# A change to a kernel

A Trainium2 kernel in raw Bass. Each change is traced through the code before it is run; then its result is given, and at the end why.

## The inputs

From the reference program:

~~~python
D_MODEL = 1024
BATCH = 1
SEQ = 128
DEPTH = 1
DEC_BATCH = 1
DEC_SEQ = 512
PAST_LEN = 128
GRID_W = 64
GLA_HEADS = 4
GLA_DK = D_MODEL // 16
GLA_DV = D_MODEL // 8
GLA_WIDTH = GLA_HEADS * GLA_DV
GATE_RANK = 16
GATE_NORM = 16.0
CHUNK = 64
POOL_WINDOWS = (2, 4, 8, 16)
POOL_GROUPS = 4
POOL_WIDTH = D_MODEL // 2
POOL_GC = POOL_WIDTH // POOL_GROUPS
MIX_WIDTH = GLA_WIDTH + POOL_WIDTH
N_EXPERTS = 16
CAPACITY_FACTOR = 2
D_FF_EXPERT = ((8 * D_MODEL // 3 + 127) // 128) * 128
SPLITS = (GLA_HEADS * GLA_DK, GLA_HEADS * GLA_DK, GLA_WIDTH, GLA_WIDTH, GATE_RANK, GATE_RANK, POOL_WIDTH)
IN_COLS = sum(SPLITS)
EPS = 1e-6
kernel_name = "hybrid_gla_pool_ecmoe_diffusion_step"
_drawn_inputs = setup_inputs
def setup_inputs(seed: int = 0) -> dict:
    key = jax.random.key(seed)
    ks = jax.random.split(key, 24)
    f32 = jnp.float32
    D = D_MODEL
    nrm = lambda k, shape, s: jax.random.normal(k, shape, f32) * s
    st_shape = (DEC_BATCH, DEPTH, GLA_HEADS, GLA_DK, GLA_DV)
    return {
        "x_prompt": nrm(ks[0], (BATCH, SEQ, D), 1.0),
        "x_sample": nrm(ks[1], (DEC_BATCH, DEC_SEQ, D), 1.0),
        "state_gla_fwd": nrm(ks[2], st_shape, 1.0),
        "state_gla_bwd": nrm(ks[3], st_shape, 1.0),
        "c": nrm(ks[4], (DEC_BATCH, D), 1.0),
        "c_ctx": nrm(ks[5], (D,), 1.0),
        "norm_mix_g": 1.0 + nrm(ks[6], (DEPTH, D), 0.02),
        "w_ada": nrm(ks[7], (DEPTH, D, 6 * D), 0.5 * D ** -0.5),
        "b_ada": nrm(ks[8], (DEPTH, 6 * D), 0.02),
        "w_in": nrm(ks[9], (DEPTH, D, IN_COLS), D ** -0.5),
        "w_a_up_f": nrm(ks[10], (DEPTH, GATE_RANK, GLA_HEADS * GLA_DK), GATE_RANK ** -0.5),
        "b_a_f": nrm(ks[11], (DEPTH, GLA_HEADS * GLA_DK), 0.1),
        "w_a_up_b": nrm(ks[12], (DEPTH, GATE_RANK, GLA_HEADS * GLA_DK), GATE_RANK ** -0.5),
        "b_a_b": nrm(ks[13], (DEPTH, GLA_HEADS * GLA_DK), 0.1),
        "gla_norm_g": 1.0 + nrm(ks[14], (DEPTH, GLA_DV), 0.02),
        "w_pool": nrm(ks[15], (DEPTH, POOL_GROUPS, POOL_GC, POOL_GC), POOL_GC ** -0.5),
        "pool_scale": 1.0 + nrm(ks[16], (DEPTH, POOL_WIDTH), 0.1),
        "w_out": nrm(ks[17], (DEPTH, MIX_WIDTH, D), MIX_WIDTH ** -0.5),
        "norm_ffn_g": 1.0 + nrm(ks[18], (DEPTH, D), 0.02),
        "w_router": nrm(ks[19], (DEPTH, D, N_EXPERTS), D ** -0.5),
        "w_e_gate": nrm(ks[20], (DEPTH, N_EXPERTS, D, D_FF_EXPERT), D ** -0.5),
        "w_e_up": nrm(ks[21], (DEPTH, N_EXPERTS, D, D_FF_EXPERT), D ** -0.5),
        "w_e_down": nrm(ks[22], (DEPTH, N_EXPERTS, D_FF_EXPERT, D), D_FF_EXPERT ** -0.5),
        "final_norm_g": 1.0 + nrm(ks[23], (D,), 0.02),
    }
def setup_inputs(seed=0):
    import zlib
    import numpy as np
    out = dict(_drawn_inputs(seed))
    spreads = {}
    factors = {'state_gla_fwd': 8.0,
     'state_gla_bwd': 8.0,
     'gla_norm_g': 8.0,
     'norm_ffn_g': 8.0,
     'final_norm_g': 2.905}
    for name, (base, spread) in spreads.items():
        noise = np.random.default_rng([zlib.crc32(name.encode()), seed]).standard_normal(out[name].shape)
        drawn = base * np.exp(spread * noise) if base else spread * noise
        out[name] = __import__('jax').numpy.asarray(drawn.astype(out[name].dtype))
    for name, factor in factors.items():
        out[name] = (out[name] * factor).astype(out[name].dtype)
    return out
~~~

## The kernel

This version passes the check below. Parts that the changes do not touch are left out, as marked.

~~~python
from contextlib import ExitStack
import concourse.bass as bass
from concourse import mybir
F32 = mybir.dt.float32
F32R = mybir.dt.float32r
U32 = mybir.dt.uint32
ALU = mybir.AluOpType
ACT = mybir.ActivationFunctionType
AX_X = mybir.AxisListType.X
P = 128
D = 1024
KD = D // P
L_LAT, L_CTX = 512, 128
T_LAT = L_LAT // P
TILES = T_LAT + 1
NTOK = L_LAT + L_CTX
LAT, CTX = 0, 1
HEADS, DK, DV, CHUNK = 4, 64, 128, 64
# ... lines 19 to 22 left out
EXPERTS = 16
# ... lines 24 to 35 left out
CH, DC = D // P, PHASE // P
RING, EXP_UNIT = 12, 3 * D
EXP_UNITS = 24
ADA_FIRST = 4
ADA_BLOCKS = 6 * D // 512
# ... lines 41 to 64 left out
    if n < FRONT:
        return FRONT_SLOTS[n]
    if ADA0 + PRE_RING <= n < WOUT0:
        return SPLIT_SLOTS[LATE_PLACES[n - ADA0 - PRE_RING]]
    return (n - (FRONT if n < WOUT0 else WOUT0 - (ADA0 - FRONT))) % PRE_RING
def pre_loads(slot, n):
    return sum(pre_slot(q) == slot for q in range(n))
def split_user(slot):
    return [n for n in range(ADA0) if PRE[n][0] == "win" and pre_split(n) == SPLIT_SLOTS.index(slot) % SPLIT][-1]
def pre_last(slot):
    return [q for q in range(NPRE) if pre_slot(q) == slot][-1]
def split_count(n):
    return n - WIN0 if n < ADA0 else WIN_UNITS + n - WOUT0 + 1
def pre_split(n):
    if n < ADA0:
        return (split_count(n) - 1) % SPLIT
    return n - WOUT0
# ... lines 82 to 87 stand in the diff
def expert_units():
    order = [(kind, 0, q) for kind in ("gate", "up") for q in range(CH)]
    return order + [("down", ph, q) for ph in range(PHASES) for q in range(4)]
BODY = expert_units()
assert len(BODY) == EXP_UNITS and EXP_UNITS % RING == 0
def parts_in(kind, q):
    return range(3 * q, min(3 * q + 3, DC)) if kind == "down" else range(q, q + 1)
HALVES = [(ph, t) for ph in range(PHASES) for t in range(ROW_TILES)]
TABLE_BANKS = (3, 5, 1, 4)
GATE_BANKS, UP_BANKS, DOWN_BANKS = (0, 3, 1, 2, 4, 5), (6, 7, 0, 3, 1, 2), (4, 5)
def state_slot(t, c, direction, start):
    first = (0, 9)[direction] if t < T_LAT else (18, 21)[direction]
    n = (2 * t if t < T_LAT else 0) + c
    return first + (n + (direction == 1) if start else n + (direction == 0))
def build(nc, x_prompt, x_sample, state_fwd, state_bwd, c, c_ctx, norm_mix_g, w_ada, b_ada, w_in,
          w_a_up_f, b_a_f, w_a_up_b, b_a_b, gla_norm_g, w_pool, pool_scale, w_out, norm_ffn_g,
          w_router, w_e_gate, w_e_up, w_e_down, final_norm_g, consts, pos, y_prompt, y_sample,
          out_fwd, out_bwd):
    ctx = ExitStack()
    with ctx:
        base = (nc.sbuf_base + 63) // 64 * 64
        KB = 1024
        RAW = base
        HT = RAW + PRE_RING * UNIT * 4
        ST = HT + 40 * KB
        SPL = RAW + RAW_SLOTS * UNIT * 4
        DR = SPL + 2 * SPLIT * UNIT * 4
        EX = DR + 40 * KB
        L0 = RAW + RING * EXP_UNIT * 4
        assert L0 == DR + 8 * KB
        def at(name, shape, dt, offset):
            return nc.alloc_sbuf_tensor_at(name, shape, dt, offset=offset)
# ... lines 120 to 132 left out
        junk2 = keep("junk2", [P, D])
# ... lines 134 to 145 left out
        rstd = keep("rstd", [P, 20])
# ... lines 147 to 155 left out
        wza_both = at("wza_both", [P, KD, SLOTS], F32R, late + 2 * KB)
        wza_hi = at("wza_hi", [P, KD, SLOTS], F32R, late + 2 * KB + KD * SLOTS * 4)
        gate_a = at("gate_a", [P, 2, D], F32, late)
        gfab = at("gfab", [P, 512], F32, late + 8 * KB)
        gfc = at("gfc", [P, 256], F32, late + 10 * KB)
        x_all = at("x_all", [P, TILES, D], F32, ST)
        zaT = at("zaT", [4 * RANK + 1, NTOK], F32, ST + 20 * KB)
        vecs = at("vecs", [V_ROWS, P], F32, ST + 23 * KB)
        lt = at("lt", [P, TILES, 512], F32, ST)
        S = at("S", [P, 24, HP, DV], F32, ST)
        x2 = at("x2", [P, TILES, D], F32, ST)
        xn = at("xn", [P, TILES, D], F32, DR)
        ada_f = [at(f"ada_f{q}", [P, UNIT], F32, SPL + (q % 2 * SPLIT + q // 2) * UNIT * 4) for q in range(4)]
        ada_l = [at(f"ada_l{q}", [P, UNIT], F32, SPL + q * UNIT * 4) for q in range(2 * SPLIT)]
        pos_col = at("pos_col", [P, 512], F32, SPL + 40 * KB)
        pos_row = at("pos_row", [8, 512], F32, SPL + 42 * KB)
        pos_sel = at("pos_sel", [8, 8, GRID_W], F32, SPL + 44 * KB)
        w0_hi = at("w0_hi", [P, UNIT], F32R, DR)
        w0_lo = at("w0_lo", [P, UNIT], F32R, DR + 8 * KB)
        junk = at("junk", [P, D], F32, late + 8 * KB)
        hT = at("hT", [P, KD, NTOK], F32, DR + 20 * KB)
# ... lines 177 to 180 left out
        attn = at("attn", [P, TILES, HEADS, P], F32, HT + 20 * KB)
        passing = [[at(f"{name}{s}", [P, 4, P], F32, HT + (10 + 20 * s + 2 * n) * KB) for s in range(2)]
                   for n, name in enumerate(("eb", "enb", "kint", "kstT", "kst"))]
        eb, enb, kint, kstT, kst = passing
        on = at("on", [P, TILES, HEADS, P], F32, HT + 10 * KB)
        pT = at("pT", [P, 4, NTOK], F32, HT + 30 * KB)
        ojunk = at("ojunk", [P, P], F32, EX + K_POOL * 4 + 2 * KB)
        mrows = at("mrows", [48, P], F32, EX + K_POOL * 4 + 2560)
        wtmp = at("wtmp", [P, 512], F32, EX + K_POOL * 4)
        xn2 = at("xn2", [P, TILES, D], F32, HT)
        xT = at("xT", [P, KD, P], F32, HT + 20 * KB)
        w_hix = at("w_hix", [P, UNIT], F32R, HT + 24 * KB)
        w_lox = at("w_lox", [P, UNIT], F32R, HT + 32 * KB)
        wrtS = at("wrtS", [P, 2, KD, EXPERTS], F32, wza_at)
        xg = at("xg", [P, ROW_TILES, 256], F32, L0)
        xe = at("xe", [P, ROW_TILES, CH, TOK], F32, L0 + 3 * KB)
        sg = at("sg", [P, len(HALVES), GCOLS], F32, L0 + 6144)
# ... lines 198 to 204 stand in the diff
        pr = at("pr", [P, TILES, EXPERTS], F32, tk)
        prm = at("prm", [P, TILES], F32, tk + 320)
        prs = at("prs", [P, TILES], F32, tk + 352)
        gv = at("gv", [EXPERTS, SLOTS], F32, tk + 384)
        gi = at("gi", [EXPERTS, SLOTS], U32, tk + 704)
        gif = at("gif", [EXPERTS, SLOTS], F32, tk + 1024)
        idxG = at("idxG", [P, EXPERTS * 3], U32, tk + 1344)
        idxS = at("idxS", [P, EXPERTS * 2], U32, tk + 1536)
        gateW = at("gateW", [P, EXPERTS * 2], F32, tk + 1664)
        idx_g = at("idx_g", [P, 3], U32, tk + 1792)
        idx_s = at("idx_s", [P, 2], U32, tk + 1824)
        gate_cur = at("gate_cur", [P, 2], F32, tk + 1856)
        brow = at("brow", [2, EXPERTS], F32, tk + 1888)
        qtab = at("qtab", [EXPERTS, 4], F32, tk + 1952)
        spare = at("spare", [EXPERTS, TOK - CAP_CTX], F32, tk + 1984)
        rowsG = at("rowsG", [EXPERTS, 3, P], F32, EX + K_COLS * 4)
# ... lines 221 to 223 left out
        own = at("own", [P, TILES, P], F32, EX + K_COLS * 4 + 1024)
        idx_f = at("idx_f", [P, 2], F32, EX + K_COLS * 4 + 3584)
        acc_sb = at("acc_sb", [P, TILES, D], F32, RAW)
        fin_g = at("fin_g", [P, D], F32, RAW + 20 * KB)
        fjunk = at("fjunk", [P, D], F32, RAW + 2 * EXP_UNIT * 4)
        ident = const[:, K_ID:K_ID + P]
# ... lines 230 to 233 left out
        psum = ctx.enter_context(nc.psum_tensor("bank", [P, 8, 512], F32))
        bank = [psum[:, n, :] for n in range(8)]
        def last_bank(t):
            b = (0, 2, 6, 4, 0)[t]
            return psum[:, b:b + 2, :].rearrange("p b n -> p (b n)")
# ... lines 239 to 258 left out
            b = bank[(0, 1, 2)[t // 2] if par == 0 else (3, 4, 7)[t // 2]]
            return b[:, t % 2 * 256:t % 2 * 256 + 256].rearrange("p (h v) -> p h v", h=HP)
        xs_dram = nc.dram_tensor("xs_dram", (NTOK, D), F32).ap()
        xn2_dram = nc.dram_tensor("xn2_dram", (NTOK, D), F32).ap()
        acc_dram = nc.dram_tensor("acc_dram", (NTOK + TOK - CAP_CTX, D), F32).ap()
        rows_dram = nc.dram_tensor("rows_dram", (3, 2, D), F32).ap()
        def sem(name):
            return ctx.enter_context(nc.semaphore(name))
        vec_in, id_in, const_in, pos_in, w0_in = map(sem, ("vec_in", "id_in", "const_in", "pos_in", "w0_in"))
        pos_set, pos_ps, x_row, ada_used, scaled, w0_h, w0_l = map(sem, ("pos_set", "pos_ps", "x_row", "ada_used", "scaled", "w0_h", "w0_l"))
        tile_in = [sem(f"tile_in{t}") for t in range(TILES)]
        small_in, up_in, state_in, xs_out, x_back, fin_in = map(sem, ("small_in", "up_in", "state_in", "xs_out", "x_back", "fin_in"))
        raw_full = [sem(f"raw_full{n}") for n in range(RING)]
        ring_full = raw_full
        xg_in = [sem(f"xg_in{t}") for t in range(ROW_TILES)]
        acc_out, xn2_out, scattered, out_done, mod_in, q_set = map(sem, (
            "acc_out", "xn2_out", "scattered", "out_done", "mod_in", "q_set"))
# ... lines 276 to 282 stand in the diff
        mod_row, mod_ps, mod_done, gate_ps, gate_out, gate_in, gatef_sb = map(sem, ("mod_row", "mod_ps", "mod_done", "gate_ps", "gate_out", "gate_in", "gatef_sb"))
        xT_ps, hl_done, hc_done, h_hi, h_lo = map(sem, ("xT_ps", "hl_done", "hc_done", "h_hi", "h_lo"))
        wza_h, wza_l, za_ps, za_sb = map(sem, ("wza_h", "wza_l", "za_ps", "za_sb"))
        la_ps, la_abs, la_exp, la_min, la_ln, la_done = map(sem, ("la_ps", "la_abs", "la_exp", "la_min", "la_ln", "la_done"))
        win_ps, evac_act, evac_dve = map(sem, ("win_ps", "evac_act", "evac_dve"))
        g_s1, g_exp, g_kst, g_attn, g_kstT, g_mask, g_kcopy, g_kv, g_kvs = map(sem, (
            "g_s1", "g_exp", "g_kst", "g_attn", "g_kstT", "g_mask", "g_kcopy", "g_kv", "g_kvs"))
        scan_done, o_ps, o_sq, o_rt, o_n = map(sem, ("scan_done", "o_ps", "o_sq", "o_rt", "o_n"))
        p_ps, p_sb, m_ps, m_hi, m_lo = map(sem, ("p_ps", "p_sb", "m_ps", "m_hi", "m_lo"))
        wo_ps, wo_ev, x2_sq, x2_rt, x2_n = map(sem, ("wo_ps", "wo_ev", "x2_sq", "x2_rt", "x2_n"))
        xt_ps, xt_act, xt_dve, lg_ps, wrt_set, brow_ps, brow_set = map(sem, (
            "xt_ps", "xt_act", "xt_dve", "lg_ps", "wrt_set", "brow_ps", "brow_set"))
        r_sub, r_exp, r_pr, r_prT = map(sem, ("r_sub", "r_exp", "r_pr", "r_prT"))
        ada_in = [sem(f"ada_in{q}") for q in range(4)]
        gate_bias, x2_rc = map(sem, ("gate_bias", "x2_rc"))
        primed = sem("primed")
        topk, idx_ps, idx_sb = map(sem, ("topk", "idx_ps", "idx_sb"))
        xe_t, xe_m, xe_done = map(sem, ("xe_t", "xe_m", "xe_done"))
        silu_done, hid_done, hT_done, y_done, gate_set = map(sem, ("silu_done", "hid_done", "hT_done", "y_done", "gate_set"))
        y_free = sem("y_free")
        xn2_ctx = sem("xn2_ctx")
        gate_half, up_half = map(sem, ("gate_half", "up_half"))
        f_sq, f_rt, f_done, f_add, own_ps, own_set = map(sem, ("f_sq", "f_rt", "f_done", "f_add", "own_ps", "own_set"))
# ... lines 306 to 316 left out
        def expert_source(e, first, kind, ph, q):
            rows_ = slice(parts_in(kind, q)[0], parts_in(kind, q)[-1] + 1)
# ... lines 319 to 322 left out
        def ring_unit(j):
            kind, _, q = BODY[j]
            n, w = len(parts_in(kind, q)), D if kind == "down" else FF
# ... lines 326 to 339 left out
        def _(sp):
# ... lines 341 to 348 left out
            for n in LOADS:
                if n == NPRE - 1:
                    sp.wait_ge(g_s1, TILES)
                    for h in range(2):
                        sp.dma_start(gfab[64 * h:64 * h + 64, :], b_ada[0:1, 5 * D + 512 * h:5 * D + 512 * h + 512].broadcast_to([64, 512])).then_inc(gate_bias, 16)
                    for q in range(4):
                        sp.dma_start(gfc[32 * q:32 * q + 32, :], b_ada[0:1, 5 * D + 256 * q:5 * D + 256 * q + 256].broadcast_to([32, 256])).then_inc(gate_bias, 16)
# ... lines 356 to 400 left out
            for t in range(TILES):
                load(acc_sb[:, t, :], acc_dram[t * P:(t + 1) * P, :], tile_in[t])
            sp.dma_start(fin_g[:, :], final_norm_g.unsqueeze(0).broadcast_to([P, D])).then_inc(fin_in, 16)
            for t in range(TILES):
                sp.wait_ge(f_done, t + 1)
                dst = y_sample[0, t * P:(t + 1) * P, :] if t < T_LAT else y_prompt[0]
                load(dst, acc_sb[:, t, :], out_done)
            sp.wait_ge(out_done, 16 * TILES)
        @block.gpsimd
        def _(pool):
# ... lines 411 to 451 left out
            for st in range(2):
                pool.dma_start(gate_a[:, st, :], rows_dram[0, st:st + 1, :].broadcast_to([P, D])).then_inc(gate_in, 16)
# ... lines 454 to 463 left out
            for t in range(TILES):
                tok = slice(t * P, (t + 1) * P)
                pool.wait_ge(wo_ev, 2 * t + 2)
                pool.dma_start(acc_dram[tok, :], x2[:, t, :]).then_inc(acc_out, 16)
                if t == 0:
                    pool.dma_start(acc_dram[NTOK:, :], x2[0:TOK - CAP_CTX, t, :]).then_inc(acc_out, 16)
                pool.wait_ge(x2_n, t + 1)
                pool.dma_start(xn2_dram[tok, :], xn2[:, t, :]).then_inc(xn2_out if t < T_LAT else xn2_ctx, 16)
            pool.wait_ge(xn2_out, 16 * T_LAT)
            def gather(t, idx):
                nc.gpsimd.indirect_dma_start(
                    out=xg[:, t, :], out_offset=None, in_=xn2_dram.rearrange("t (q n) -> (t q) n", q=4),
                    in_offset=bass.IndirectOffsetOnAxis(ap=idx, axis=0)).then_inc(xg_in[t], 16)
            pool.wait_ge(unit_used, NSPLIT)
            pool.wait_ge(idx_sb, 1)
            gather(0, idxG[:, 0:1])
            pool.wait_ge(idx_sb, 2)
            gather(1, idxG[:, 1:2])
            pool.wait_ge(idx_sb, 3)
# ... lines 483 to 489 stand in the diff
            for q in range(4):
                step(nc.gpsimd.memset(iota[32 * q:32 * q + 32, 1, 0:1], float(q)))
            w = 1
            while w < P:
                for a in range(2):
                    step(nc.gpsimd.tensor_scalar(iota[:, a, w:2 * w], iota[:, a, 0:w], float(2 * w * (a + 1)), None, ALU.add))
                w *= 2
            for t in range(TILES):
                a = t // T_LAT
                nc.gpsimd.tensor_scalar(own[:, t, :], iota[:, a, :], float(t * P * 2 * (a + 1)), idx_f[:, a:a + 1], ALU.add, ALU.is_equal).then_inc(own_set, 1)
            steps0 = n[0]
            def rows_of(i):
                for t in range(ROW_TILES):
                    pool.wait_ge(xg_in[t], 16 * i + 16)
                pool.wait_ge(xe_t, 3 * i + 3)
                nc.gpsimd.tensor_copy(idx_g[:, :], idxG[:, bass.ds(3 * i + 3, 3)]).then_inc(pool_step, 1)
# ... lines 506 to 511 left out
                pool.wait_ge(y_done, 2 * i + 4)
                pool.sem_inc(pool_turn, 1)
                for a, y in ((0, yab), (1, yc)):
# ... lines 515 to 526 left out
        def _(act):
            n = [0]
            def tokens(t):
                rows_ = slice(t * P, (t + 1) * P)
# ... lines 531 to 550 left out
            act.dma_start(pos_col[:, :], pos[0:P, 512:D]).then_inc(pos_in, 16)
# ... lines 552 to 558 left out
            step(nc.scalar.activation(rstd[:, TILES:TILES + 1], eps[:, :], ACT.Sqrt))
            def square(t):
                act.wait_ge(*((x_pos, t + 1) if t < T_LAT else (tile_in[t], 16)))
                nc.scalar.activation(junk[:, :], x_all[:, t, :], ACT.Square, accum_out=ss[:, t:t + 1]).then_inc(x_sq, 1)
                act.wait_ge(x_sq, t + 1)
                nc.scalar.activation(rstd[:, t:t + 1], ss[:, t:t + 1], ACT.Sqrt, bias=eps[:, :], scale=1.0 / D).then_inc(x_rt, 1)
# ... lines 565 to 668 left out
            def o_squares(tiles):
                act.wait_ge(o_ps, tiles[-1] + 1)
                for t in tiles:
                    for h in range(HEADS):
                        nc.scalar.activation(ojunk[:, :], o_bank(t, h % 2)[:, h // 2, :], ACT.Square,
                                             accum_out=ss[:, t * HEADS + h:t * HEADS + h + 1]).then_inc(o_sq, 1)
                        act.wait_ge(o_sq, t * HEADS + h + 1)
                cols = slice(tiles[0] * HEADS, tiles[-1] * HEADS + HEADS)
                nc.scalar.activation(rstd[:, cols], ss[:, cols], ACT.Sqrt, bias=eps[:, :], scale=1.0 / DV).then_inc(o_rt, 1)
# ... lines 678 to 688 left out
            def square_row(t):
                act.wait_ge(wo_ev, 2 * t + 2)
                nc.scalar.activation(junk2[:, :], x2[:, t, :], ACT.Square, accum_out=ss[:, t:t + 1]).then_inc(x2_sq, 1)
                act.wait_ge(x2_sq, t + 1)
                nc.scalar.activation(rstd[:, t:t + 1], ss[:, t:t + 1], ACT.Sqrt, bias=eps[:, :], scale=1.0 / D).then_inc(x2_rt, 1)
# ... lines 694 to 709 left out
            nc.scalar.activation(rstd[:, TILES:TILES + 1], eps[:, :], ACT.Sqrt).then_inc(primed, 1)
            square_row(T_LAT)
            act.wait_ge(x2_rc, 1)
            nc.scalar.activation(xn2[:, T_LAT, :], x2[:, T_LAT, :], ACT.Copy, scale=rstd[:, T_LAT:TILES]).then_inc(x2_n, 1)
            turned_row(T_LAT, 0)
            turned_row(T_LAT, 1)
            exps(T_LAT)
            def silu(k, i):
                if k < len(HALVES) - 1:
                    act.wait_ge(gate_half, 5 * i + k + 1)
                else:
                    act.wait_ge(unit_used, unit(CH - 1, i) + 1)
                act.wait_ge(hT_done, 6 * i + k + 1)
                nc.scalar.activation(sg[:, k, :], bank[GATE_BANKS[k]][:, 0:GCOLS], ACT.Silu).then_inc(silu_done, 1)
            with act.Fori(0, EXPERTS) as i:
                for k in range(len(HALVES)):
                    silu(k, i)
# ... lines 727 to 737 stand in the diff
        @block.vector
        def _(dve):
            n = [0]
            def step(ins):
                n[0] += 1
                ins.then_inc(dve_step, 1)
                dve.wait_ge(dve_step, n[0])
            def part(ins):
                n[0] += 1
                ins.then_inc(dve_step, 1)
            def fence():
                dve.wait_ge(dve_step, n[0])
            def low(u):
                dve.wait_ge(hi_done, split_count(u))
                hi, lo = (w_hi[:, pre_split(u), :], w_lo[:, pre_split(u), :]) if pre_split(u) < SPLIT else (w_hix[:, :], w_lox[:, :])
                nc.vector.tensor_tensor(lo, raw[:, pre_slot(u), :], hi, ALU.subtract).then_inc(lo_done, 1)
            def place(t):
# ... lines 755 to 758 left out
                nc.vector.tensor_tensor(x_all[:, t, 512:D], x_all[:, t, 512:D], pos_col[:, :], ALU.add).then_inc(x_pos, 1)
            def norm(t):
                dve.wait_ge(x_rt, t + 1)
                step(nc.vector.reciprocal(rstd[:, t:t + 1], rstd[:, t:t + 1]))
                nc.vector.tensor_scalar(xn[:, t, :], x_all[:, t, :], rstd[:, t:t + 1], None, ALU.mult).then_inc(x_norm, 1)
# ... lines 764 to 776 left out
            nc.vector.tensor_copy(pos_sel[:, :, :], ident[0:8, 0:8].unsqueeze(2).broadcast_to([8, 8, GRID_W])).then_inc(pos_set, 1)
            nc.vector.reduce_sum(parts_of[:, :], ident.rearrange("p (j r) -> p r j", j=4)[:, 0:2, :], AX_X).then_inc(parts_set, 1)
            def scale_rows(half):
                ks = slice(4 * half, 4 * half + 4)
                dve.wait_ge(mod_done, 2 * half + 2)
                gm = vecT[:, V_GMIX + 4 * half:V_GMIX + 4 * half + 4].unsqueeze(2).broadcast_to([P, 4, 2])
                nc.vector.scalar_tensor_tensor(out=scaleA[:, ks, :], in0=modT[:, 8 + 4 * half:12 + 4 * half, :], scalar=1.0, in1=gm, op0=ALU.add, op1=ALU.mult).then_inc(
                    scaled if half == 0 else mod_done, 1)
                if half == 0:
# ... lines 786 to 788 left out
            def modulated(k):
                for s, lo, hi, done in ((LAT, 0, L_LAT, hl_done), (CTX, L_LAT, NTOK, hc_done)):
                    nc.vector.tensor_scalar(hT[:, k, lo:hi], hT[:, k, lo:hi], scaleA[:, k, s:s + 1],
                                            modT[:, k, s:s + 1], ALU.mult, ALU.add).then_inc(done, 1)
# ... lines 793 to 860 left out
            def gla_decays(t):
# ... lines 862 to 871 left out
                for a in range(2):
                    end = ebs[:, a].rearrange("p h (c t) -> p h c t", c=2)[:, :, :, CHUNK - 1 if a == 0 else 0]
                    part(nc.vector.tensor_copy(dec[:, t, a], end))
                    part(nc.vector.scalar_tensor_tensor(out=qds[:, a], in0=qk[:, 0], scalar=DK ** -0.5, in1=ebs[:, a], op0=ALU.mult, op1=ALU.mult))
                    part(nc.vector.tensor_tensor(kis[:, a], qk[:, 1], ens[:, a], ALU.mult))
                fence()
                for a in range(2):
                    ins = nc.vector.tensor_tensor(kss[:, a].rearrange("p h (c t) -> p (h c) t", c=2),
                                                  kis[:, a].rearrange("p h (c t) -> p (h c) t", c=2),
                                                  dec[:, t, a].rearrange("p h c -> p (h c)").unsqueeze(2).broadcast_to([P, 4, CHUNK]), ALU.mult)
# ... lines 882 to 885 left out
            def scores(t):
# ... lines 887 to 889 left out
                for par in range(2):
                    part(nc.vector.tensor_tensor(scratch[par], bank[4 + par][:, :].rearrange("p (a h t) -> p a h t", a=2, h=HP), masks, ALU.mult))
# ... lines 892 to 900 left out
            def scan(t, ch, direction, signal=None):
                a, b = state_slot(t, ch, direction, True), state_slot(t, ch, direction, False)
                for hp in range(HP):
                    ins = nc.vector.scalar_tensor_tensor(out=S[:, b, hp, :], in0=S[:, a, hp, :], scalar=dec[:, t, direction, hp, ch:ch + 1],
                                                         in1=S[:, b, hp, :], op0=ALU.mult, op1=ALU.add)
# ... lines 906 to 929 left out
            nc.vector.scalar_tensor_tensor(out=scaleF[:, :, :], in0=modT[:, 32:40, :], scalar=1.0, in1=gf, op0=ALU.add, op1=ALU.mult).then_inc(mod_done, 1)
# ... lines 931 to 943 left out
            def mix_low(blocks, ctx_bank, done, unit_between=None):
                for q, (m, b) in enumerate(blocks):
                    dve.wait_ge(m_hi, done + q + 1)
                    nc.vector.scalar_tensor_tensor(out=mix[:, 0:T_LAT, 1, mix_at(m), :], in0=bank[b][:, :].rearrange("p (t n) -> p t n", t=T_LAT),
                                                   scalar=mix_scale(m), in1=mix[:, 0:T_LAT, 0, mix_at(m), :], op0=ALU.mult, op1=ALU.subtract).then_inc(m_lo, 1)
# ... lines 949 to 951 left out
                for m, _ in blocks:
                    h = m % HEADS
                    nc.vector.scalar_tensor_tensor(out=mix[:, T_LAT, 1, mix_at(m), :], in0=bank[ctx_bank][:, h * P:(h + 1) * P],
                                                   scalar=mix_scale(m), in1=mix[:, T_LAT, 0, mix_at(m), :], op0=ALU.mult, op1=ALU.subtract).then_inc(m_lo, 1)
            def o_norm(tiles, pair):
                dve.wait_ge(o_rt, pair + 1)
                cols = slice(tiles[0] * HEADS, tiles[-1] * HEADS + HEADS)
                step(nc.vector.reciprocal(rstd[:, cols], rstd[:, cols]))
                for t in tiles:
                    dve.wait_ge(evac_act, 9 + t + 1)
                    for par in range(2):
                        r = rstd[:, t * HEADS:(t + 1) * HEADS].rearrange("p (h q) -> p h q", q=2)[:, :, par].unsqueeze(2).broadcast_to([P, HP, DV])
                        step(nc.vector.tensor_tensor(on[:, t].rearrange("p (h q) v -> p h q v", q=2)[:, :, par], o_bank(t, par), r, ALU.mult))
                    nc.vector.tensor_tensor(on[:, t], on[:, t], proj[:, t, 3, :].rearrange("p (h v) -> p h v", h=HEADS), ALU.mult).then_inc(o_n, 1)
# ... lines 966 to 973 left out
            for st in (LAT, CTX):
                nc.vector.tensor_tensor(wrtS[:, st], wrt[:, :, :], scaleF[:, :, st].unsqueeze(2).broadcast_to([P, KD, EXPERTS]), ALU.mult).then_inc(wrt_set, 1)
# ... lines 976 to 979 left out
            def residual(t, half):
                cols = slice(half * 512, half * 512 + 512)
                if t < T_LAT:
                    dve.wait_ge(wo_ps, 2 * t + half + 1)
                else:
                    dve.wait_ge(unit_used, split_count(WOUT0 + 2 * half + 1))
                step(nc.vector.tensor_tensor(wtmp[:, :], bank[2 * (t % 2) + half][:, :], gate_a[:, CTX if t == T_LAT else LAT, cols], ALU.mult))
                nc.vector.tensor_tensor(x2[:, t, cols], x2[:, t, cols], wtmp[:, :], ALU.add).then_inc(wo_ev, 1)
                dve.wait_ge(wo_ev, 2 * t + half + 1)
            def norm2(t):
                dve.wait_ge(x2_rt, t + 1)
                step(nc.vector.reciprocal(rstd[:, t:t + 1], rstd[:, t:t + 1]))
                nc.vector.tensor_scalar(xn2[:, t, :], x2[:, t, :], rstd[:, t:t + 1], None, ALU.mult).then_inc(x2_n, 1)
# ... lines 993 to 1002 left out
            def share(t):
                dve.wait_ge(r_exp, t + 1)
                step(nc.vector.reciprocal(prs[:, t:t + 1], prs[:, t:t + 1]))
                nc.vector.tensor_scalar(pr[:, t, :], pr[:, t, :], prs[:, t:t + 1], None, ALU.mult).then_inc(r_pr, 1)
# ... lines 1007 to 1032 left out
            def slot_rows(out, slots, n, q, scalar, add):
                return nc.vector.scalar_tensor_tensor(out=out, in0=slots.unsqueeze(1).broadcast_to([EXPERTS, q, n]), scalar=scalar,
                                                      in1=qtab[:, 0:q].unsqueeze(2).broadcast_to([EXPERTS, q, n]), op0=ALU.mult, op1=add)
            def quarters(table):
                return table.rearrange("e (q s) -> e q s", q=4)
            def rows_tile(i, t):
# ... lines 1039 to 1042 left out
                nc.vector.tensor_tensor(xe[:, t], xe[:, t], mtab[:, 2 + st, :].unsqueeze(2).broadcast_to([P, CH, TOK]), ALU.mult).then_inc(xe_m, 1)
# ... lines 1044 to 1055 left out
            for r in range(CAP_LAT // 8):
# ... lines 1057 to 1059 left out
                if r == 2:
                    dve.wait_ge(x2_rt, TILES)
                    nc.vector.reciprocal(rstd[:, T_LAT:TILES], rstd[:, T_LAT:TILES]).then_inc(x2_rc, 1)
# ... lines 1063 to 1090 left out
            nc.vector.tensor_copy(idxS[:, :].rearrange("p (e t) -> p e t", t=2), tables[:, 0]).then_inc(idx_sb, 1)
            nc.vector.tensor_copy(gateW[:, :].rearrange("p (e t) -> p e t", t=2), tables[:, 1]).then_inc(idx_sb, 1)
            dve.wait_ge(idx_sb, 5)
            dve.sem_inc(hT_done, 6)
            def activated(k, i):
                dve.wait_ge(silu_done, 6 * i + k + 1)
                if k < len(HALVES) - 1:
                    dve.wait_ge(up_half, 5 * i + k + 1)
                else:
                    dve.wait_ge(unit_used, unit(2 * CH - 1, i) + 1)
                nc.vector.tensor_tensor(sg[:, k, :], sg[:, k, :], bank[UP_BANKS[k]][:, 0:GCOLS], ALU.mult).then_inc(hid_done, 1)
            def turned_over(k, i):
                ph, t = HALVES[k]
                dve.wait_ge(hid_done, 6 * i + k + 1)
                nc.vector.transpose(hidT[:, ph, t], sg[:, k, :].rearrange("p (r c) -> p c r", c=DC)).then_inc(hT_done, 1)
            def weigh(i, last):
                dve.wait_ge(unit_used, unit(EXP_UNITS - 1, i) + 1)
# ... lines 1108 to 1122 stand in the diff
                    activated(3 * ph, i)
                    activated(3 * ph + 1, i)
                    turned_over(3 * ph, i)
                    activated(3 * ph + 2, i)
                    turned_over(3 * ph + 1, i)
                    turned_over(3 * ph + 2, i)
                if not last:
                    rows_in(i + 1)
                weigh(i, last)
            rows_tile(0, 1)
            rows_tile(0, 2)
            dve.wait_ge(gate_bias, 96)
            dve.wait_ge(gate_ps, 2)
            nc.vector.tensor_tensor(gfab[:, :], gfab[:, :], bank[6][:, :], ALU.add).then_inc(gatef_sb, 1)
            nc.vector.tensor_tensor(gfc[:, :], gfc[:, :], bank[7][:, 0:256], ALU.add).then_inc(gatef_sb, 1)
            dve.wait_ge(gatef_sb, 2)
            dve.sem_inc(y_done, 2)
            with dve.Fori(0, EXPERTS - 1) as i:
                expert(i, False)
            expert(EXPERTS - 1, True)
            def gathered(t):
                dve.wait_ge(tile_in[t], 32)
                dve.wait_ge(own_ps, 2 * t + 2)
                nc.vector.tensor_tensor(acc_sb[:, t, :], acc_sb[:, t, :], last_bank(t), ALU.add).then_inc(f_add, 1)
# ... lines 1147 to 1166 stand in the diff
                nc.tensor.matmul(out, xh, wh, start=first, stop=False)
                nc.tensor.matmul(out, xh, wl, start=False, stop=False)
                return nc.tensor.matmul(out, xl, wh, start=False, stop=last)
            def split_ready(u):
                pe.wait_ge(hi_done, split_count(u))
                pe.wait_ge(lo_done, split_count(u))
            def parts(u, k):
                if pre_split(u) == SPLIT:
                    return [w[:, :].rearrange("p (k n) -> p k n", k=k) for w in (w_hix, w_lox)]
                a = pre_split(u)
                return [w[:, a, :].rearrange("p (k n) -> p k n", k=k) for w in (w_hi, w_lo)]
            pe.wait_ge(vec_in, 16 * 7)
            pe.wait_ge(id_in, 16)
            nc.tensor.transpose(bank[7][:, 0:V_ROWS], vecs[:, :], ident[0:V_ROWS, 0:V_ROWS]).then_inc(vecT_ps, 1)
            def pos_rows(t):
                if t == 0:
# ... lines 1183 to 1206 left out
            def ada_turn(b):
# ... lines 1208 to 1211 left out
                for j in range(4):
                    last = nc.tensor.transpose(turn_bank(b)[:, j * P:(j + 1) * P], modrow[:, p % 2, j * P:(j + 1) * P], ident)
                last.then_inc(mod_ps, 1)
            def turn_tile(t):
# ... lines 1216 to 1218 left out
                for q in range(2):
                    if t >= 2:
                        pe.wait_ge(xT_act if q == 0 else xT_dve, t - 1)
                    for k in range(4):
                        last = nc.tensor.transpose(bank[2 * (t % 2) + q][:, k * P:(k + 1) * P], xn[:, t, (4 * q + k) * P:(4 * q + k + 1) * P], ident)
# ... lines 1224 to 1239 left out
            def decay_rows(kk):
# ... lines 1241 to 1244 left out
                for cols, out in ((slice(0, L_LAT), bank[5][0:SLOTS, :]), (slice(L_LAT, NTOK), bank[6][0:SLOTS, 0:P])):
                    nc.tensor.matmul(out, wza_both[:, kk, :], hT_part(0, kk)[:, cols], start=kk == 0, stop=False)
                    last = nc.tensor.matmul(out, wza_hi[:, kk, :], hT_part(1, kk)[:, cols], start=False, stop=kk == KD - 1)
# ... lines 1248 to 1257 left out
            def first_block(kk, wh, wl):
                pe.wait_ge(h_hi, kk + 1)
                pe.wait_ge(h_lo, kk + 1)
                for t in range(TILES):
                    tok = slice(t * P, (t + 1) * P)
# ... lines 1263 to 1284 left out
            def gla_1(t):
# ... lines 1286 to 1293 left out
                for cq in range(4):
                    nc.tensor.transpose(bank[2][:, cq * P:(cq + 1) * P], proj[:, t, 0, cq * P:(cq + 1) * P], ident)
# ... lines 1296 to 1298 left out
            for b in range(1, 4):
                for kh in range(2):
# ... lines 1301 to 1303 left out
                    for t in range(TILES):
                        tok = slice(t * P, (t + 1) * P)
# ... lines 1306 to 1321 left out
            def gla_2(t):
# ... lines 1323 to 1326 left out
                for a in range(2):
                    for h in range(HEADS):
                        hp, r = h // 2, slice(h % 2 * DK, h % 2 * DK + DK)
# ... lines 1330 to 1334 left out
                for cc in range(4):
                    last = nc.tensor.transpose(bank[6][:, cc * P:(cc + 1) * P], kstT[s][:, cc, :], ident)
                last.then_inc(g_kstT, 1)
            def gla_3(t):
                s = t % 2
                pe.wait_ge(g_kcopy, t + 1)
                for q in range(4):
                    for ch in range(2):
                        rows_ = slice(ch * CHUNK, (ch + 1) * CHUNK)
# ... lines 1344 to 1381 left out
            nc.tensor.transpose(bank[6][0:48, 0:P], modT[:, 16:40, :].rearrange("p k s -> p (k s)"), ident).then_inc(mod_ps, 1)
            def o_rows(t):
                for hp in range(HP):
# ... lines 1385 to 1387 left out
                    for a in range(2):
                        for ch in range(2):
                            tok = slice(ch * CHUNK, (ch + 1) * CHUNK)
                            for par in range(2):
                                r = slice(par * DK, par * DK + DK)
# ... lines 1393 to 1406 left out
            def mixed(t, half, kh, ks):
                u = WOUT0 + 2 * half + kh
                if t == 0:
                    split_ready(u)
                turned_over = t == 0 and half == 0
                start = kh == int(turned_over)
                if t >= 2 and start and ks[0] == 0:
                    pe.wait_ge(wo_ev, 2 * (t - 2) + half + 1)
                wh, wl = parts(u, 4)
                for k in ks:
                    kk = 4 * kh + k
                    last = product(bank[2 * (t % 2) + half][:, :], mix[:, t, 0, mix_at(kk), :], mix[:, t, 1, mix_at(kk), :], wh[:, k, :], wl[:, k, :],
# ... lines 1419 to 1424 left out
            def turn_row(t):
                pe.wait_ge(x2_n, t + 1)
                for q in range(2):
# ... lines 1428 to 1432 left out
                    for k in range(4):
                        last = nc.tensor.transpose(bank[4 + q][:, k * P:(k + 1) * P], xn2[:, t, (4 * q + k) * P:(4 * q + k + 1) * P], ident)
                    last.then_inc(xt_ps, 1)
            def logits(t):
# ... lines 1437 to 1448 left out
                nc.tensor.matmul(out, ident[0:2, st:st + 1].broadcast_to([2, P]), brow[:, :], start=False, stop=True).then_inc(lg_ps, 1)
            def idle_products(n):
                for _ in range(n):
                    nc.tensor.matmul(bank[2][:, 0:P], ident, ident, start=True, stop=True)
# ... lines 1453 to 1461 left out
            for m, b in HEAD_MIX:
                if b == 7:
                    pe.wait_ge(o_n, TILES)
                for t in range(T_LAT):
                    last = nc.tensor.transpose(bank[b][:, t * P:(t + 1) * P], on[:, t, m, :], ident)
                last.then_inc(m_ps, 1)
            for m, _ in HEAD_MIX:
                last = nc.tensor.transpose(bank[HEAD_CTX][:, m * P:(m + 1) * P], on[:, T_LAT, m, :], ident)
# ... lines 1470 to 1494 left out
            for t in range(T_LAT):
                last = nc.tensor.transpose(bank[6][0:EXPERTS, t * P:(t + 1) * P], pr[:, t, :], ident)
# ... lines 1497 to 1499 left out
            def turn_table(out, table):
                return nc.tensor.transpose(out, table, ident[0:EXPERTS, 0:EXPERTS])
# ... lines 1502 to 1504 left out
            def turn_probs():
                pe.wait_ge(r_pr, TILES)
                nc.tensor.transpose(bank[7][0:EXPERTS, P:2 * P], pr[:, T_LAT, :], ident).then_inc(r_prT, 1)
# ... lines 1508 to 1538 left out
            def down(j, i):
                kind, ph, q = BODY[j]
                w = ring_unit(j)
                for n, c in enumerate(parts_in(kind, q)):
                    first, stop = ph == 0 and c == 0, ph == PHASES - 1 and c == DC - 1
                    for h in range(2):
                        for t in range(2):
                            r = 64 * h + 32 * t
                            nc.tensor.matmul(bank[DOWN_BANKS[0]][r:r + 32, :], hidT[:, ph, t, c, :], w[:, n, 512 * h:512 * h + 512], start=first, stop=stop)
                    for g in range(4):
                        last = nc.tensor.matmul(bank[DOWN_BANKS[1]][32 * g:32 * g + 32, 0:256], hidT[:, ph, 2, c, :], w[:, n, 256 * g:256 * g + 256], start=first, stop=stop)
                last.then_inc(unit_used, 1)
            def gate_free(k, i):
                if i == 0:
                    return
                if GATE_BANKS[k] in DOWN_BANKS:
                    pe.wait_ge(y_done, 2 * i + 1 + DOWN_BANKS.index(GATE_BANKS[k]))
                else:
                    pe.wait_ge(hid_done, 6 * (i - 1) + UP_BANKS.index(GATE_BANKS[k]) + 1)
            def up_free(k, i):
                if UP_BANKS[k] in GATE_BANKS:
                    pe.wait_ge(silu_done, 6 * i + GATE_BANKS.index(UP_BANKS[k]) + 1)
                elif i == 0:
                    pe.wait_ge(y_done, 2)
                else:
                    pe.wait_ge(hid_done, 6 * (i - 1) + k + 1)
            def expert(i, first):
# ... lines 1566 to 1605 left out
                        for t in range(ROW_TILES):
                            k = 3 * ph + t
                            last = into(j, k)
                            if k == len(HALVES) - 1:
                                last.then_inc(unit_used, 1)
                            elif j == 2 * CH - 1:
                                last.then_inc(up_half, 1)
                for j in range(2 * CH, EXP_UNITS):
                    _, ph, q = BODY[j]
                    if q == 0:
                        pe.wait_ge(hT_done, 6 * i + 3 * ph + 9)
                    if j == 2 * CH:
                        pe.wait_ge(silu_done, 6 * i + 6)
                        pe.wait_ge(y_done, 2 * i + 2)
                    loaded(j, i)
                    down(j, i)
# ... lines 1622 to 1642 stand in the diff
        "w_a_up_f", "b_a_f", "w_a_up_b", "b_a_b", "gla_norm_g", "w_pool", "pool_scale", "w_out", "norm_ffn_g",
        "w_router", "w_e_gate", "w_e_up", "w_e_down", "final_norm_g"]
_OUTS = [(1, L_CTX, D), (1, L_LAT, D), (1, 1, HEADS, DK, DV), (1, 1, HEADS, DK, DV)]
def shape_constants():
    import numpy as np
    k = np.zeros((P, K_COLS), np.float32)
    i = np.arange(P)
    same = i[:, None] // CHUNK == i[None, :] // CHUNK
    k[:, K_ID:K_ID + P] = np.eye(P)
    k[:, K_TRIF:K_TRIF + P] = same & (i[:, None] <= i[None, :])
    k[:, K_TRIB:K_TRIB + P] = same & (i[:, None] >= i[None, :])
    for g, w in enumerate(POOLS):
        for s, seg in ((LAT, GRID_W), (CTX, L_CTX)):
            start = i // seg * seg
            lo = np.maximum(i - w // 2, start)
            hi = np.minimum(i - w // 2 + w - 1, start + seg - 1)
            m = ((i[:, None] >= lo) & (i[:, None] <= hi)).astype(np.float32) / (hi - lo + 1).astype(np.float32)
            k[:, K_POOL + (2 * g + s) * P:K_POOL + (2 * g + s + 1) * P] = m - np.eye(P, dtype=np.float32)
    rows_n = L_LAT // GRID_W
    row = np.repeat(np.arange(rows_n), GRID_W).astype(np.float32)
    col = np.tile(np.arange(GRID_W), rows_n).astype(np.float32)
    quarter = D // 4
# ... lines 1665 to 1683 left out
~~~

## The check

Each version is built for the chip and then run in the instruction-level simulator with its race detector on. The run must end, and the outputs must be finite and agree with the reference within bounds. A version can fail by a data race, a semaphore race, a deadlock, NaN or inf, wrong values, a read of memory that it has not written, or a refusal by the build. The simulator fills memory that was never written with NaN and refuses most reads of bytes that still belong to an earlier tile. The race detector takes semaphore waits and drains, with what follows from them, as order. Queue order serves between TensorE's matmuls and transposes, except in the row-tile case below; on another engine it does not order a compute instruction's write after an earlier compute instruction's read, whatever the distance. It also counts as data races, when nothing orders them, two engines on one PSUM bank and 32-partition quadrant, reads included; two matmuls from different row tiles of one tiling mode into one bank and quadrant; and two Pool instructions in which different Q7 cores both read or both write the same 16 partitions, the cores being counted from each operand's start partition. A wait on an engine's compute instruction covers its earlier compute instructions. Most reads of SBUF or PSUM bytes last written under another tensor's name are refused, padding included.

## Change 1, to the kernel above

~~~diff
--- before.py
+++ after.py
@@ -82,6 +82,7 @@
 def slot_user(n):
     users = [q for q in range(n) if PRE[q][0] != "ada" and pre_split(q) == pre_split(n)]
     return users[-1] if users else None
+ADDED = 2
 EXP_SLOTS = (0, 1, 8, 9, 10, 11, 4, 7, 5, 6, 2, 3)
 V_C, V_CCTX, V_BADA, V_GMIX, V_GFFN, V_GGLA, V_PSC, V_ROWS = 0, 8, 16, 64, 72, 80, 81, 85
 K_ID, K_TRIF, K_TRIB, K_POOL, K_COLS = 0, 128, 256, 384, 384 + 8 * 128
@@ -198,7 +199,6 @@
         hidT = at("hidT", [P, PHASES, ROW_TILES, DC, TOK], F32, L0 + 14592)
         yab = at("yab", [P, 512], F32, L0 + 23040)
         yc = at("yc", [P, 256], F32, L0 + 25088)
-        ycw = at("ycw", [P, D], F32, L0 + 26 * KB)
         tk = EX + K_COLS * 4 + 4 * KB
         prT_l = at("prT_l", [EXPERTS, L_LAT], F32, EX + K_POOL * 4 + 2 * KB)
         prT_c = at("prT_c", [EXPERTS, L_CTX], F32, EX + K_TRIF * 4)
@@ -276,7 +276,6 @@
         hi_done, lo_done, unit_used = map(sem, ("hi_done", "lo_done", "unit_used"))
         act_step, dve_step, pool_step = map(sem, ("act_step", "dve_step", "pool_step"))
         cleared, pool_turn = sem("cleared"), sem("pool_turn")
-        padded = sem("padded")
         vecT_ps, vecT_sb, cond_set, parts_set = map(sem, ("vecT_ps", "vecT_sb", "cond_set", "parts_set"))
         x_pos, x_sq, x_rt, x_norm = map(sem, ("x_pos", "x_sq", "x_rt", "x_norm"))
         xT_act, xT_dve = map(sem, ("xT_act", "xT_dve"))
@@ -483,7 +482,6 @@
             pool.wait_ge(xn2_ctx, 16)
             gather(2, idxG[:, 2:3])
             pool.wait_ge(idx_sb, 5)
-            nc.gpsimd.memset(ycw[:, :], 0.0).then_inc(padded, 1)
             step(nc.gpsimd.tensor_copy(idx_f[:, :], idxS[:, 2 * EXPERTS - 2:2 * EXPERTS]))
             for h in range(2):
                 step(nc.gpsimd.memset(iota[64 * h:64 * h + 64, 0, 0:1], float(h)))
@@ -727,11 +725,11 @@
             nc.scalar.activation(rstd[:, TILES:TILES + 1], eps[:, :], ACT.Sqrt).then_inc(f_sq, 1)
             act.wait_ge(f_sq, 1)
             for t in range(TILES):
-                if t < T_LAT:
+                if t < ADDED:
                     act.wait_ge(f_add, t + 1)
                 else:
-                    act.wait_ge(own_ps, 2 * TILES)
-                nc.scalar.activation(fjunk[:, :], acc_sb[:, t, :] if t < T_LAT else last_bank(t), ACT.Square,
+                    act.wait_ge(own_ps, 2 * t + 2)
+                nc.scalar.activation(fjunk[:, :], acc_sb[:, t, :] if t < ADDED else last_bank(t), ACT.Square,
                                      accum_out=ss[:, t:t + 1]).then_inc(f_sq, 1)
                 act.wait_ge(f_sq, t + 2)
                 nc.scalar.activation(rstd[:, t:t + 1], ss[:, t:t + 1], ACT.Sqrt, bias=eps[:, :], scale=1.0 / D).then_inc(f_rt, 1)
@@ -1108,15 +1106,9 @@
                 dve.wait_ge(gate_set, i + 1)
                 dve.wait_ge(y_free, i + 1)
                 nc.vector.scalar_tensor_tensor(out=yab[:, :], in0=bank[DOWN_BANKS[0]][:, :], scalar=gate_cur[:, 0:1], in1=gfab[:, :], op0=ALU.mult, op1=ALU.mult).then_inc(y_done, 1)
+                nc.vector.scalar_tensor_tensor(out=yc[:, :], in0=bank[DOWN_BANKS[1]][:, 0:256], scalar=gate_cur[:, 1:2], in1=gfc[:, :], op0=ALU.mult, op1=ALU.mult).then_inc(y_done, 1)
                 if not last:
-                    nc.vector.scalar_tensor_tensor(out=yc[:, :], in0=bank[DOWN_BANKS[1]][:, 0:256], scalar=gate_cur[:, 1:2], in1=gfc[:, :], op0=ALU.mult, op1=ALU.mult).then_inc(y_done, 1)
                     dve.wait_ge(y_done, 2 * i + 4)
-                    return
-                dve.wait_ge(padded, 1)
-                for q in range(4):
-                    r = slice(32 * q, 32 * q + 32)
-                    nc.vector.scalar_tensor_tensor(out=ycw[r, 256 * q:256 * q + 256], in0=bank[DOWN_BANKS[1]][r, 0:256], scalar=gate_cur[r, 1:2], in1=gfc[r, :],
-                                                   op0=ALU.mult, op1=ALU.mult).then_inc(y_done, 1)
             def expert(i, last):
                 nc.vector.tensor_copy(gate_cur[:, :], gateW[:, bass.ds(2 * i, 2)]).then_inc(gate_set, 1)
                 for ph in range(PHASES):
@@ -1147,20 +1139,15 @@
             def final(t):
                 dve.wait_ge(f_rt, t + 1)
                 step(nc.vector.reciprocal(rstd[:, t:t + 1], rstd[:, t:t + 1]))
-                if t < T_LAT:
+                if t < ADDED:
                     dve.wait_ge(f_add, t + 1)
-                nc.vector.scalar_tensor_tensor(out=acc_sb[:, t, :], in0=acc_sb[:, t, :] if t < T_LAT else last_bank(t), scalar=rstd[:, t:t + 1],
+                nc.vector.scalar_tensor_tensor(out=acc_sb[:, t, :], in0=acc_sb[:, t, :] if t < ADDED else last_bank(t), scalar=rstd[:, t:t + 1],
                                                in1=fin_g[:, :], op0=ALU.mult, op1=ALU.mult).then_inc(f_done, 1)
             dve.wait_ge(fin_in, 16)
-            gathered(0)
-            gathered(1)
-            final(0)
-            gathered(2)
-            final(1)
-            gathered(3)
-            final(2)
-            final(3)
-            final(4)
+            for t in range(ADDED):
+                gathered(t)
+            for t in range(TILES):
+                final(t)
         @block.tensor
         def _(pe):
             def product(out, xh, xl, wh, wl, first, last):
@@ -1622,21 +1609,26 @@
             for i in range(EXPERTS):
                 expert(i, i == 0)
             def last_rows(t):
+                b = (0, 2, 6, 4, 0)[t]
                 if t == 0:
                     pe.wait_ge(own_set, TILES)
                 if t == TILES - 1:
                     pe.wait_ge(f_add, 1)
+                if t >= ADDED:
                     pe.wait_ge(tile_in[t], 32)
-                pe.wait_ge(y_done, 2 * EXPERTS + (1 if t < TILES - 2 else 5))
-                b = (0, 2, 6, 4, 0)[t]
+                    if b in DOWN_BANKS:
+                        pe.wait_ge(y_done, 2 * EXPERTS + 2)
+                    for half in range(2):
+                        nc.tensor.matmul(bank[b + half], ident, acc_sb[:, t, half * 512:half * 512 + 512], start=True, stop=False)
+                pe.wait_ge(y_done, 2 * EXPERTS + (1 if t < T_LAT else 2))
                 for half in range(2):
-                    cols = slice(half * 512, half * 512 + 512)
                     r = slice(64 * half, 64 * half + 64)
-                    if t == TILES - 1:
-                        nc.tensor.matmul(bank[b + half], ident, acc_sb[:, t, cols], start=True, stop=False)
-                        nc.tensor.matmul(bank[b + half], own[:, t, :], ycw[:, cols], start=False, stop=True).then_inc(own_ps, 1)
-                    else:
-                        nc.tensor.matmul(bank[b + half], own[r, t, :], yab[r, :], start=True, stop=True).then_inc(own_ps, 1)
+                    if t < T_LAT:
+                        nc.tensor.matmul(bank[b + half], own[r, t, :], yab[r, :], start=t < ADDED, stop=True).then_inc(own_ps, 1)
+                        continue
+                    for q in (2 * half, 2 * half + 1):
+                        last = nc.tensor.matmul(bank[b + half][:, q % 2 * 256:q % 2 * 256 + 256], own[32 * q:32 * q + 32, t, :], yc[32 * q:32 * q + 32, :], start=False, stop=True)
+                    last.then_inc(own_ps, 1)
             for t in range(TILES):
                 last_rows(t)
 _INS = ["x_prompt", "x_sample", "state_gla_fwd", "state_gla_bwd", "c", "c_ctx", "norm_mix_g", "w_ada", "b_ada", "w_in",
~~~

### Trace

1. The hunks, in order.
 - `ADDED = 2` is a new module constant.
 - `ycw` ([P, D] at L0 + 26 KB) is removed.
 - The semaphore `padded` is removed.
 - The Pool memset of `ycw`, with its increment, is removed.
 - ACT's tail loop: for t >= 2 `Square` reads `last_bank(t)` after `own_ps >= 2t + 2`.
 - DVE `weigh`: `yc` is now also written for the last expert, in place of four quadrant writes into `ycw`.
 - DVE `final` and its driver: `gathered` runs for t = 0, 1 only, then `final` for 0 to 4.
 - PE `last_rows`: tiles 2, 3, 4 first copy `acc_sb` into PSUM through `ident`. Tile 4 then multiplies 32-partition slices of `own` and `yc`.

2. Removed names. Do any readers of `ycw` or `padded` remain? The DVE wait on `padded`, the writes of `ycw` and the PE read of `ycw` all go in the same diff, and no other printed line names them. The Pool memset was not a `step`, so the `n[0]` count used by `steps0` does not move. This closes.

3. Counts of `y_done`. DVE does `dve.sem_inc(y_done, 2)` at the start, and each of 16 experts adds 2. For i = 0 the value goes 2 to 4; for i = 7, 16 to 18; for i = 15, 32 to 33 after `yab` and 34 after `yc`. The old last expert reached 37 through four `ycw` writes, which explains the old `2 * EXPERTS + 5`. The new PE waits are 33 for t < 4 and 34 for t = 4 or for banks in `DOWN_BANKS`. Both are reachable. Pool's `pool.wait_ge(y_done, 2 * i + 4)` reads 32 at i = 14, and any wait for 34 at i = 15 would also be met.

4. `yc` overwritten by the last expert. Could expert 14's scatter still be reading it? DVE waits `dve.wait_ge(y_free, i + 1)` before both writes. The lines that increment `y_free` are left out. The same wait already protected `yab` for this expert, and Pool handles `((0, yab), (1, yc))` in one turn. `gate_cur[:, 1:2]` comes from the `gate_set` copy that DVE waits on. Nothing printed shows a conflict here.

5. Early PSUM copies for t = 2 (banks 6 and 7). Are those banks still read by DVE as `UP_BANKS` k = 0, 1? The last down phase waits `hT_done >= 6*15 + 3 + 9 = 102`. DVE supplies 6 + 6*16 = 102 only after the last `turned_over`, itself behind every `activated`. So the reads are complete before PE gets past `expert`. For t = 3, banks 4 and 5 are the down banks, and the new `pe.wait_ge(y_done, 2 * EXPERTS + 2)` covers both DVE reads. The bank contents are free in both cases.

6. `acc_sb` for t = 2, 3, 4. `pe.wait_ge(tile_in[t], 32)` precedes the read. DVE does not touch `acc_sb[:, 2]` until `final(2)`, which waits `f_rt >= 3`. That follows ACT's wait for `own_ps >= 6`, behind PE's reads of that tile. For t = 4 the wait is `own_ps >= 10`. The write-after-read is ordered.

7. Readers of the result banks. For t = 2, ACT squares banks 6 and 7 after `own_ps >= 6`; DVE `final(2)` reads them after `f_rt >= 3`. For t = 4, banks 0 and 1 were used by t = 0: PE waits `f_add >= 1`, which is DVE's `gathered(0)` read. ACT reads `acc_sb` for t = 0, not the bank. DVE takes one PSUM input plus SBUF `fin_g`, which is legal. No two engines meet on a bank here.

8. Accumulation flags. For t = 2 the `ident` matmul uses `start=True` over a whole bank, setting every column bit; `own[r, t, :]` with `start=t < ADDED`, False, then adds. For t = 4 the two 256-column products per bank add onto set bits. The arithmetic gives acc plus the last expert's rows. By the column bits, values would be right if writes are serialised.

9. Row tiles for t < 4. half = 0 uses partitions 0 to 63 and bank b; half = 1 uses 64 to 127 and bank b + 1. Different row tiles land in different banks: (0,1), (2,3), (6,7), (4,5). The preceding `ident` products take all 128 rows, which is another tiling mode. This pair is harmless.

10. Row tiles for t = 4, with b = 0. half = 0 runs `for q in (2 * half, 2 * half + 1)`:
 - q = 0: `own[0:32, 4, :]` by `yc[0:32, :]`, row tile at 0, into bank 0 columns 0:256, output partitions 0 to 127.
 - q = 1: `own[32:64, 4, :]` by `yc[32:64, :]`, row tile at 32, into bank 0 columns 256:512, same partitions.

 Both have K = 32, one tiling mode, different row tiles, and the same bank in all four quadrants. Is there a wait between them? The loop body is the matmul alone; the only increment is `last.then_inc(own_ps, 1)` after both. half = 1 repeats it with q = 2 and 3 (rows 64 and 96) in bank 1. Do disjoint columns help? The Trainium skill's PSUM page states that different row tiles cannot access one bank at the same time and that software must order them; its collision unit is bank and quadrant, not address. TensorE's queue order is not enough: the skill's TensorE page shows matmuls of different row groups starting about 4 ns apart and running concurrently. The removed 128-row product with zero-padded `ycw` used a single full-height row tile per bank, so this pair did not exist.

11. Operand legality. Start partitions 0, 32, 64, 96 are the row-tile positions the skill lists. The products are fp32, 256 columns, each inside one bank, so no refusal of these operands by the build appears in them.

12. Weighing. The counts, bank hand-overs and, by the column bits, the accumulation values close. The two unsynchronised pairs in tile 4's `last_rows` (q = 0 with 1 in bank 0, q = 2 with 3 in bank 1) are met on every schedule, since no wait lies between them. The hidden `y_free` lines are only a minor doubt. The forecast is a data race reported as a PSUM conflict between row tiles.

Verdict before the run: it fails with a data race (chance of passing: 4 in 100).

### Result

The version failed with a data race.

~~~text
PsumBankConflict: PSUM bank conflict (core 0): PE WRITE(bank) and the earlier PE WRITE(bank) both use PSUM bank 0, partitions 0-31, and nothing orders them: the earlier instruction is PE instruction #10400 and engine PE is only synchronized with PE instructions through #10387. PSUM collision: two Tensor Engine matmuls from different row tiles (stationary operands at SBUF partitions 0 and 32, tiling mode 32x128) write the same PSUM bank quadrant (partitions 0-127 and 0-127) without ordering. The PE array runs different row tiles of one tiling mode concurrently; on trn2 this is NRT error 1004 (PSUM_COLLISION) at 4 or more fp32 columns per matmul and silently wrong sums at 1-2 columns.
Prior Instruction I-13352 :  PE Matmult wait:S[y_done]>=34 out=[dt.float32@bank_set:[[4096, 128], [1, 256]]] in=[dt.float32@yc_131_set:[[256, 32], [1, 256]], dt.float32@own_153_set+512:[[640, 32], [1, 128]]] start_tensor_calc=False stop_tensor_calc=True tile_size=(32, 128) tile_position=(0, 0) 
Current Instruction I-13353 :  PE Matmult out=[dt.float32@bank_set+256:[[4096, 128], [1, 256]]] in=[dt.float32@yc_131_set+8192:[[256, 32], [1, 256]], dt.float32@own_153_set+20992:[[640, 32], [1, 128]]] start_tensor_calc=False stop_tensor_calc=True tile_size=(32, 128) tile_position=(32, 0)  update:S[own_ps]++1
~~~

## Why change 1 failed

Another version passed the same check. Against the failing version:

~~~diff
--- before.py
+++ after.py
@@ -728,7 +728,7 @@
                 if t < ADDED:
                     act.wait_ge(f_add, t + 1)
                 else:
-                    act.wait_ge(own_ps, 2 * t + 2)
+                    act.wait_ge(own_ps, 2 * t + (2 if t < T_LAT else 4))
                 nc.scalar.activation(fjunk[:, :], acc_sb[:, t, :] if t < ADDED else last_bank(t), ACT.Square,
                                      accum_out=ss[:, t:t + 1]).then_inc(f_sq, 1)
                 act.wait_ge(f_sq, t + 2)
@@ -1626,9 +1626,10 @@
                     if t < T_LAT:
                         nc.tensor.matmul(bank[b + half], own[r, t, :], yab[r, :], start=t < ADDED, stop=True).then_inc(own_ps, 1)
                         continue
-                    for q in (2 * half, 2 * half + 1):
-                        last = nc.tensor.matmul(bank[b + half][:, q % 2 * 256:q % 2 * 256 + 256], own[32 * q:32 * q + 32, t, :], yc[32 * q:32 * q + 32, :], start=False, stop=True)
-                    last.then_inc(own_ps, 1)
+                    for q in (half, half + 2):
+                        last = nc.tensor.matmul(bank[b + q // 2][:, q % 2 * 256:q % 2 * 256 + 256], own[32 * q:32 * q + 32, t, :], yc[32 * q:32 * q + 32, :], start=False, stop=half == 1)
+                        last.then_inc(own_ps, 1)
+                    pe.wait_ge(own_ps, 2 * t + 2 * half + 2)
             for t in range(TILES):
                 last_rows(t)
 _INS = ["x_prompt", "x_sample", "state_gla_fwd", "state_gla_bwd", "c", "c_ctx", "norm_mix_g", "w_ada", "b_ada", "w_in",
~~~

The fault is in `last_rows(4)`, where `b` is 0. For half 0, `for q in (2 * half, 2 * half + 1)` issues q = 0 (`own[0:32, 4, :]`, `yc[0:32, :]`, columns 0:256) and then q = 1 (rows 32:64, columns 256:512). Both write bank 0, partitions 0-127, from row tiles 0 and 32 of one 32x128 mode. No wait lies between them, and PE was synchronized with its own instructions only through #10387, before #10400. These are I-13352 and I-13353. Half 1 does the same in bank 1 with q = 2 and 3; that pair is likely, since the message does not name it.

The rule is in the message and in the skill's PSUM and TensorE pages: different row tiles of one tiling mode run concurrently and may not write one bank and quadrant at once, even in disjoint columns. The removed code used one full-height `own[:, t, :]` by `ycw[:, cols]` product per bank, so it had no such pair.

The repair is a cure. `for q in (half, half + 2)` pairs q = 0 (bank 0) with q = 2 (bank 1). `pe.wait_ge(own_ps, 2 * t + 2 * half + 2)` holds PE at 10, then 12, so q = 1 and 3 start only after both finish. ACT's last wait moves from 10 to 12 to match.

A chip would be harmed: the skill gives error 1004 at 4 or more columns, and these have 256 (not run).

The trace in hindsight. The forecast was right. Step 10 decided it: it laid out q = 0 and 1 in bank 0, found no wait between them, and refused both disjoint columns and queue order as protection. The message names that pair; the bank 1 pair in the same step stays likely. Step 9's closing also stands: for t = 0 to 3 the halves write different banks. Step 4 rests on left-out `y_free` lines and says so. The repair leaves the paths of steps 3 to 5 unchanged, and in step 6 it changes only the t = 4 wait, from 10 to 12; its pass in the simulator settles their doubts there; on a chip they are not run.

To carry over. When one full-height matmul is split into products over 32-partition slices of the contraction, list each product's row tile, bank and output partitions, and look for a completion wait between any two row tiles that write the same bank and quadrant, even in separate columns.
